# A change to a kernel

A Trainium2 kernel in raw Bass. Each change is traced through the code before it is run; then its result is given, and at the end why.

## The inputs

From the reference program:

~~~python
D_MODEL = 1024
BATCH = 1
SEQ = 256
DEPTH = 2
N_HEADS_A = 8
HEAD_DIM_A = 64
D_A = N_HEADS_A * HEAD_DIM_A
ATTN_PATTERNS = ((128, 1), (512, 4), (2048, 16))
ATTN_BLOCK = 128
NUM_BUCKETS = 32
MAX_DISTANCE = 2048
N_HEADS_M = 4
HEAD_DIM_M = 128
D_M = N_HEADS_M * HEAD_DIM_M
CONV_K = 4
MLSTM_CHUNK = 128
P_IN = 3 * D_A + 2 * D_M
D_FF = 2816
N_EXPERTS = 8
TOP_K = 2
D_FF_E = 3584
N_DENSE = (DEPTH + 1) // 2
N_MOE = DEPTH // 2
ALPHA = (2.0 * DEPTH) ** 0.25
BETA = (8.0 * DEPTH) ** -0.25
LN_EPS = 1e-5
CONV_CH = D_MODEL // 4
CONV_WIDTH = 31
MOBA_HEADS = 4
MOBA_HEAD_DIM = D_MODEL // 16
MOBA_WIDTH = MOBA_HEADS * MOBA_HEAD_DIM
MOBA_BLOCK = 256
MOBA_TOPK = 3
MOBA_Q_CHUNK = 64
GLA_HEADS = 4
GLA_WIDTH = D_MODEL // 2
GLA_DV = GLA_WIDTH // GLA_HEADS
GLA_DK = GLA_DV // 2
GLA_GATE_RANK = 16
GLA_TAU = 16.0
GLA_CHUNK = 32
MIX_WIDTH = CONV_CH + MOBA_WIDTH + GLA_WIDTH
FFN_CONV_WIDTH = 3
NORM_EPS = 1e-6
NEG_INF = -1e30
COL_A = 2 * CONV_CH
COL_B = 3 * MOBA_WIDTH
def setup_inputs(seed=0):
    out = dict(first_inputs(seed))
    for name, value in second_inputs(seed + 1).items():
        if name != "x":
            out[name + "_2"] = value
    return out
def setup_inputs(seed=0):
    import zlib
    import numpy as np
    out = dict(_drawn_inputs(seed))
    spreads = {}
    factors = {'b_gate': 8.0,
     'conv_b': 2.947,
     'm_norm_g': 6.485,
     'router_b': 7.921,
     'conv_b_2': 2.705,
     'conv_ln_b_2': 6.216,
     'gla_gate_b_2': 2.734,
     'ffn_conv_b_2': 3.057}
    for name, (base, spread) in spreads.items():
        noise = np.random.default_rng([zlib.crc32(name.encode()), seed]).standard_normal(out[name].shape)
        drawn = base * np.exp(spread * noise) if base else spread * noise
        out[name] = __import__('jax').numpy.asarray(drawn.astype(out[name].dtype))
    for name, factor in factors.items():
        out[name] = (out[name] * factor).astype(out[name].dtype)
    return out
~~~

## The kernel

This version passes the check below. Parts that the changes do not touch are left out, as marked.

~~~python
from contextlib import ExitStack
import numpy as np
import concourse.bass as bass
from concourse import mybir
ALU = mybir.AluOpType
ACT = mybir.ActivationFunctionType
F32 = mybir.dt.float32
F32R = mybir.dt.float32r
BF16 = mybir.dt.bfloat16
I32 = mybir.dt.int32
AX_X = mybir.AxisListType.X
P = 128
TT = 2
S = TT * P
D = 1024
KC = D // P
HALF = 512
NEG = -1e30
ALPHA = 4.0 ** 0.25
LN_EPS = 1e-5
# ... lines 21 to 27 left out
D_FF = 2816
E_N, D_FF_E = 8, 3584
# ... lines 30 to 40 left out
STEP = 3
FFC = 256
MIX1_UNITS = 27
DENSE_STEPS = D_FF // FFC
MOE_STEPS = D_FF_E // FFC
LAYER1_UNITS = MIX1_UNITS + STEP * DENSE_STEPS
EXPERT_UNITS = STEP * MOE_STEPS
MIX2_UNITS = 15
# ... lines 49 to 54 left out
QUARTERS = ((0, 0), (0, 1), (1, 0), (1, 1))
# ... lines 56 to 64 left out
FROW = 32
# ... lines 66 to 71 stand in the diff
GATE_COL = 2304
# ... lines 73 to 78 left out
def constants():
# ... lines 80 to 86 left out
    count = (((dist >= 0) & (dist <= 128)).astype(np.float32) + ((dist >= 0) & (dist % 4 == 0))
# ... lines 88 to 109 left out
class Count:
    def __init__(self, const, terms=()):
        self.const, self.terms = const, tuple(terms)
    def __add__(self, n):
        if isinstance(n, Count):
            return Count(self.const + n.const, self.terms + n.terms)
        return Count(self.const + n, self.terms)
    def __mul__(self, n):
        return Count(self.const * n, [(r, k * n) for r, k in self.terms])
    def loop(self, register, step):
        return Count(self.const, self.terms + ((register, step),))
    def value(self, scale=1, plus=0):
        out = self.const * scale + plus
        for register, k in self.terms:
            out = register * (k * scale) + out
        return out
    def turns(self, ring):
        assert all(k % ring == 0 for _, k in self.terms)
        return Count(self.const // ring, [(r, k // ring) for r, k in self.terms])
# ... lines 129 to 138 left out
    shape = list(ap.shape)
    shape[axis] = n
    return ap.to_broadcast(shape)
def build(nc, A, out):
    ctx = ExitStack()
    with ctx:
        def sb(name, shape, dt=F32, scope=None):
            return (scope or ctx).enter_context(nc.sbuf_tensor(name, shape, dt))
        S_ = Signals(nc, ctx)
# ... lines 148 to 152 left out
        xT_hi = sb("xT_hi", [P, KC, S], F32R)
        xT_lo = sb("xT_lo", [P, KC, S], F32R)
# ... lines 155 to 160 left out
        zeros = sb("zeros", [32, HALF], BF16)
        stat = sb("stat", [P, 192])
        norm_gb = sb("norm_gb", [P, 2, D])
# ... lines 164 to 221 left out
                hT_hi = sb("hT_hi", [P, 2, 2, S], F32R, scope=s)
                hT_lo = sb("hT_lo", [P, 2, 2, S], F32R, scope=s)
# ... lines 224 to 240 left out
        with ExitStack() as b2:
# ... lines 242 to 247 left out
                xn = sb("xn", [P, TT, D], scope=s)
# ... lines 249 to 276 left out
            with ExitStack() as s:
# ... lines 278 to 282 left out
                h2_hi = sb("h2_hi", [P, 2, 2, S], F32R, scope=s)
                h2_lo = sb("h2_lo", [P, 2, 2, S], F32R, scope=s)
# ... lines 285 to 287 left out
        ps = ctx.enter_context(nc.psum_tensor("ps", [P, 8, HALF], F32))
# ... lines 289 to 291 left out
        F1 = {"h": hf, "h_ready": S_.h1_ready, "h_hi_ready": S_.h1_hi_ready, "h_lo_ready": S_.h1_lo_ready}
        F2 = {"h": h2f, "h_ready": S_.h2_ready, "h_hi_ready": S_.h2_hi_ready, "h_lo_ready": S_.h2_lo_ready}
        def bank(b, *shape):
            n = int(np.prod(shape))
            v = ps[:, b:b + -(-n // HALF), :].rearrange("p b n -> p (b n)")[:, 0:n]
            if len(shape) == 2:
                v = v.rearrange("p (a b) -> p a b", a=shape[0])
            if len(shape) == 3:
                v = v.rearrange("p (a b c) -> p a b c", a=shape[0], b=shape[1])
            return v
# ... lines 302 to 304 left out
        def _(sp):
# ... lines 306 to 314 left out
            def feed_forward(u, w13, w2, steps):
                hidden = steps * FFC
                def val(j):
                    return w13[:, 0:hidden].rearrange("(k p) (j n) -> p k j n", p=P, n=FFC)[:, :, j, :]
                def gat(j):
                    return w13[:, hidden:2 * hidden].rearrange("(k p) (j n) -> p k j n", p=P, n=FFC)[:, :, j, :]
                def down(j):
                    return w2.rearrange("(j c p) n -> p j c n", p=P, c=2)[:, j, :, :]
                load(u, val(0), UW)
                load(u + 1, gat(0), UW)
                pairs = (steps - 1) // 2
                with sp.Fori(0, pairs) as i:
                    for q in range(2):
                        at = (u + (2 + STEP * q)).loop(i, 2 * STEP)
                        load(at, val(i * 2 + (1 + q)), UW)
                        load(at + 1, gat(i * 2 + (1 + q)), UW)
                        load(at + 2, down(i * 2 + q), UW)
                for j in range(2 * pairs + 1, steps):
                    at = u + (2 + STEP * (j - 1))
                    load(at, val(j), UW)
                    load(at + 1, gat(j), UW)
                    load(at + 2, down(j - 1), UW)
                load(u + (STEP * steps - 1), down(steps - 1), UW)
            def expert_up(e, j, gate):
                c0 = gate * D_FF_E + j * FFC
# ... lines 340 to 394 left out
            with sp.Fori(0, 2) as L:
                u = block2_units(extra).loop(L, LAYER2_UNITS)
                w_in = A["w_in_2"][L]
                for n, c0 in enumerate(IN2_COLS):
                    load(u + n, columns(w_in, c0, 256), UW)
# ... lines 400 to 406 stand in the diff
        def _(pool):
# ... lines 408 to 414 left out
            pool.wait_ge(S_.bias_stored, 16)
# ... lines 416 to 422 stand in the diff
                row(CONV_B_COL, 4, A["conv_b"][L].rearrange("(c p) -> c p", p=P))
# ... lines 424 to 427 left out
                for at, g in ((0, 4), (FROW, 0)):
                    pool.dma_start(w_if[:, :, at:at + 4], A["w_if"][L].rearrange("(c p) g -> p c g", p=P)[:, :, g:g + 4])\
                        .then_inc(S_.p1_loaded, 16)
# ... lines 431 to 437 stand in the diff
                with pool.If(L == 0):
                    pool.nop()
# ... lines 440 to 452 stand in the diff
                p2(rows2[0:62, 0, :], A["conv_w_2"][L].rearrange("k (c p) -> (k c) p", p=P))
# ... lines 454 to 473 left out
                for k in POOL_TAPS[1:]:
                    pool.drain()
                    m = pool.tensor_tensor(conv_part, conv_part, tap2[:, k % 2], ALU.add)
# ... lines 477 to 483 stand in the diff
            def unit_parts(u, k, n):
                pe.wait_ge(S_.lo_ready, u.value(plus=RAW + 1))
                slot = u.const % SPL
                return [w[:, slot, 0:k * n].rearrange("p (k n) -> p k n", k=k) for w in (w_hi, w_lo)]
            def product(out, lhs, rhs, first, last):
# ... lines 489 to 499 stand in the diff
                        between()
                m.then_inc(S_.unit_used, 1)
            def project_tok(u, outs, chunks, n):
                w = unit_parts(u, len(chunks), n)
                for t in range(TT):
                    for k, c in enumerate(chunks):
                        m = product(outs[t], [v[:, t * P:(t + 1) * P] for v in c], [v[:, k, :] for v in w],
                                    k == 0, k == len(chunks) - 1)
                m.then_inc(S_.unit_used, 1)
# ... lines 509 to 536 stand in the diff
                    for c in range(2):
                        for t in range(TT):
                            for h in range(2):
                                m = pe_sum(ps[:, 2 * t + h, :], [v[:, odd, c, t * P:(t + 1) * P] for v in (hh, hl)],
                                           [v[:, c, h * HALF:(h + 1) * HALF] for v in w])
# ... lines 542 to 560 stand in the diff
                def blocks(h):
# ... lines 562 to 582 left out
            def to_T(src, done, first):
                for b in range(2):
                    o = bank(first + b, 2, TT, P)
                    for c in range(2):
                        for t in range(TT):
                            m = pe.transpose(o[:, c, t, :], src(t, 2 * b + c), ident)
                    m.then_inc(done, 1)
            def mixer1(L, u):
# ... lines 591 to 599 stand in the diff
                def values():
                    pe.wait_ge(S_.p1_loaded, L * 96 + 96)
                    pe.sem_inc(S_.pe_passed, 1)
# ... lines 603 to 687 left out
                def branch(at, chunks, b):
                    w = unit_parts(at, 4, HALF)
                    for c in range(4):
                        for k in range(4):
                            m = product(bank(b, 4, S)[:, c, :], [v[:, k, c * P:(c + 1) * P] for v in w], chunks[k], k == 0, k == 3)
# ... lines 693 to 701 stand in the diff
                pe.transpose(ps[:, 7, 0:ROWS1], rows1[:], ident[0:ROWS1, 0:ROWS1]).then_inc(S_.p1_cols_psum, 1)
                T(2)
# ... lines 704 to 733 left out
                for m_, (kind, c) in enumerate(MERGE_UNITS):
# ... lines 735 to 750 left out
                    else:
                        if (kind, c) == ("m", 0):
                            pe.wait_ge(S_.yT_lo_ready, L * 4 + 4)
                        if (kind, c) == ("m", 1):
# ... lines 755 to 761 stand in the diff
                    parts = unit_parts(u + 22, KC, w)
                    for half in range(2):
                        pe.wait_ge(S_.xT_lo_ready, L * 12 + (6 + 2 * half))
                        for t in range(TT):
                            for k in range(4 * half, 4 * half + 4):
# ... lines 767 to 778 stand in the diff
# ... lines 779 to 785 left out
            def experts(extra):
# ... lines 787 to 793 left out
                def up(at, half):
                    w = unit_parts(at, KC, FFC)
                    for k in range(KC):
                        m = product(ps[:, (6, 2)[half], 0:FFC], [v[:, k, :] for v in (xg_hi, xg_lo)],
                                    [v[:, k, :] for v in w], k == 0, k == KC - 1)
                    m.then_inc(S_.unit_used, 1)
# ... lines 800 to 804 left out
                def down(at, n, first=False, last=False):
                    pe.wait_ge(S_.heT_lo_ready, n.value(plus=1))
                    w = unit_parts(at, 2, D)
                    for c in range(2):
                        for h in range(2):
                            m = product(ps[:, 4 + h, :], [v[:, 0, 0, c * P:(c + 1) * P] for v in (hT_hi, hT_lo)],
                                        [v[:, c, h * HALF:(h + 1) * HALF] for v in w], first and c == 0, last and c == 1)
                    m.then_inc(S_.unit_used, 1)
# ... lines 813 to 880 left out
                pe.wait_ge(S_.put_ready, item.value(plus=2))
                pe.wait_ge(S_.eo_lo_ready, item.value(plus=2))
                pe.wait_ge(S_.y_added, item.value(4, 1))
# ... lines 884 to 901 stand in the diff
# ... lines 902 to 1003 left out
# ... lines 1004 to 1014 stand in the diff
# ... lines 1015 to 1017 left out
# ... lines 1018 to 1026 stand in the diff
                    experts(pe.value_load(extra_sb[0:1, 0:1], min_val=0, max_val=1))
            extra = pe.value_load(extra_sb[0:1, 0:1], min_val=0, max_val=1)
# ... lines 1029 to 1036 stand in the diff
                act.wait_ge(raw_landed[u.const % RAW], u.turns(RAW).value(16, 16))
                act.wait_ge(S_.unit_used, u.value(plus=1))
                act.activation(w_hi[:, u.const % SPL, 0:width], raw[:, u.const % RAW, 0:width], ACT.Copy)\
                   .then_inc(S_.hi_ready, 1)
            def split_next(u):
                for n in range(AHEAD):
# ... lines 1043 to 1052 stand in the diff
                    act.activation(dst[:, 2 * b:2 * b + 2, :], bank(first + b, 2, S), ACT.Copy).then_inc(done, 1)
            def square_root(ready, done, count, v):
                act.wait_ge(ready, count)
                act.activation(v, v, ACT.Sqrt).then_inc(done, 1)
            def feed_forward(u, steps, count, hh, sig, gated):
                def step(j, at, odd, dyn, first):
                    if not first:
                        split(at + 1)
                        split(at + 2)
                    gated(at, odd, dyn, at + (2 if first else 3))
                    act.wait_ge(sig["h_ready"], dyn.value(plus=3))
                    act.activation(hh[:, odd], sig["h"][:, odd].rearrange("p (c n) -> p c n", c=2), ACT.Copy)\
                       .then_inc(sig["h_hi_ready"], 1)
                step(0, u, 0, count, True)
                pairs = (steps - 1) // 2
                with act.Fori(0, pairs) as i:
                    for q in range(2):
                        step(None, (u + (2 + STEP * q)).loop(i, 2 * STEP), (1 + q) % 2, (count + (1 + q)).loop(i, 2), False)
                for j in range(2 * pairs + 1, steps):
                    step(j, u + (2 + STEP * (j - 1)), j % 2, count + j, False)
# ... lines 1073 to 1077 left out
            def conv2(at, odd, dyn, after):
                act.wait_ge(S_.h2_ready, dyn.value(plus=1))
                used(at)
                act.activation(u_a[:, odd, :, 2:], bank(4 + 2 * odd, 2, S), ACT.Copy).then_inc(S_.ua_ready, 1)
                split(after)
                used(at + 1)
                act.activation(u_g[:, odd, :, 2:], bank(5 + 2 * odd, 2, S), ACT.Copy).then_inc(S_.ug_ready, 1)
                act.wait_ge(S_.ca_ready, dyn.value(plus=1))
                act.activation(c_a[:, odd], c_a[:, odd], ACT.Silu).then_inc(S_.silu2_ready, 1)
            def mixer1(L, u):
# ... lines 1088 to 1094 stand in the diff
                act.wait_ge(S_.p1_cols_psum, L + 1)
                act.activation(cols1[:], ps[:, 7, 0:ROWS1], ACT.Copy).then_inc(S_.p1_cols_ready, 1)
# ... lines 1097 to 1161 left out
                for m_, (kind, c) in enumerate(MERGE_UNITS):
# ... lines 1163 to 1170 left out
                    if m_ == 7:
                        for c_ in range(HM):
                            act.wait_ge(S_.yT_psum, L * 4 + 3 + c_ // 2)
                            m = act.activation(yM_hi[:, c_, :], bank(4, HM, S)[:, c_, :], ACT.Copy,
                                               scale=cols1[:, GAIN_M_COL + c_:GAIN_M_COL + c_ + 1])
# ... lines 1176 to 1187 left out
                for b in range(4):
                    act.wait_ge(S_.merged_ready, L * 4 + b + 1)
                    act.activation(xT_hi[:, 2 * b:2 * b + 2, :], ga[:, 2 * b:2 * b + 2, :], ACT.Copy).then_inc(S_.xT_hi_ready, 1)
                for n, (c0, w) in enumerate(WO_UNITS):
# ... lines 1192 to 1198 stand in the diff
                act.wait_ge(S_.rexp_in, 1)
                act.activation(rt[:, 0], rt[:, 0], ACT.Exp).then_inc(S_.rexp_out, 1)
            def experts(extra):
                def tokens(item):
                    act.wait_ge(S_.xg_psum, item.value(plus=1))
                    for b in range(2):
                        act.activation(xg_hi[:, 4 * b:4 * b + 4, :], bank(b, 4, P), ACT.Copy).then_inc(S_.xg_hi_ready, 1)
# ... lines 1206 to 1250 left out
                expert_out(at)
# ... lines 1252 to 1258 stand in the diff
                out(0)
                act.activation(avT[:, :, CW - 1:], bank(0, 2, S), ACT.Copy).then_inc(S_.proj2_out, 1)
# ... lines 1261 to 1263 left out
                act.activation(cols2[:], ps[:, 7, 0:250], ACT.Copy).then_inc(S_.p2_cols_ready, 1)
# ... lines 1265 to 1317 left out
                act.activation(yA_hi[:, 0:2, :], cvT[:], ACT.Copy).then_inc(S_.yT2_hi_ready, 1)
# ... lines 1319 to 1321 left out
                for q in range(2):
                    act.wait_ge(S_.oc_ready, L * 2 + (q + 1))
                    act.activation(yM_hi[:, 2 * q:2 * q + 2, :], oc[:, 2 * q:2 * q + 2, :], ACT.Copy).then_inc(S_.yT2_hi_ready, 1)
# ... lines 1325 to 1331 stand in the diff
            act.activation(bvec[:], ps[0:HA, 0, 0:BUCKET_W], ACT.Copy).then_inc(S_.bvec_ready, 1)
# ... lines 1333 to 1356 left out
        def _(dve):
            def split(u, width=UW):
                dve.wait_ge(S_.hi_ready, u.value(plus=RAW + 1))
                dve.tensor_tensor(w_lo[:, u.const % SPL, 0:width], raw[:, u.const % RAW, 0:width],
                                  w_hi[:, u.const % SPL, 0:width].bitcast(F32), ALU.subtract).then_inc(S_.lo_ready, 1)
            def split_next(u):
                for n in range(AHEAD):
# ... lines 1364 to 1374 stand in the diff
                    dve.wait_ge(ready, count + b + 1)
                    dve.tensor_tensor(dst[:, 2 * b:2 * b + 2, :], bank(first + b, 2, S), hi[:, 2 * b:2 * b + 2, :].bitcast(F32),
# ... lines 1377 to 1423 stand in the diff
                        split(at + 1)
                        split(at + 2)
                    hidden(at, odd, dyn, at + (2 if first else 3))
                    dve.wait_ge(sig["h_hi_ready"], dyn.value(plus=1))
                    dve.tensor_tensor(hl[:, odd], sig["h"][:, odd].rearrange("p (c n) -> p c n", c=2),
                                      hh[:, odd].bitcast(F32), ALU.subtract).then_inc(sig["h_lo_ready"], 1)
                step(u, 0, count, True)
                pairs = (steps - 1) // 2
                with dve.Fori(0, pairs) as i:
                    for q in range(2):
                        step((u + (2 + STEP * q)).loop(i, 2 * STEP), (1 + q) % 2, (count + (1 + q)).loop(i, 2), False)
                for j in range(2 * pairs + 1, steps):
                    step(u + (2 + STEP * (j - 1)), j % 2, count + j, False)
# ... lines 1437 to 1445 left out
            def convolve1(L):
                dve.wait_ge(S_.proj1_out, L * OUT1 + 2)
                dve.wait_ge(S_.p1_cols_ready, L + 1)
                for k in range(CONV_K):
                    for c in range(HM):
                        src, w = xmT[:, c, k:k + S], cols1[:, 4 * k + c:4 * k + c + 1]
# ... lines 1452 to 1458 left out
            def mixer1(L, u):
# ... lines 1460 to 1467 left out
                def negative_max(sc, mx):
                    dve.drain()
                    dve.reduce_max(mx, sc, AX_X)
                    dve.drain()
# ... lines 1472 to 1478 stand in the diff
                split(u + 4)
# ... lines 1480 to 1606 left out
                low(3)
# ... lines 1608 to 1617 stand in the diff
                dve.drain()
                dve.tensor_tensor(rw_lo[:], rw_raw[:], rw_hi[:].bitcast(F32), ALU.subtract).then_inc(S_.rw_split, 1)
# ... lines 1620 to 1662 left out
            def experts(extra):
# ... lines 1664 to 1729 left out
                for t in range(TT):
# ... lines 1731 to 1740 stand in the diff
# ... lines 1741 to 1874 left out
                for q in range(2):
                    dve.wait_ge(S_.yT2_hi_ready, L * 4 + 3 + q)
                    dve.tensor_tensor(yM_lo[:, 2 * q:2 * q + 2, :], oc[:, 2 * q:2 * q + 2, :],
# ... lines 1878 to 1892 stand in the diff
                    def columns(src, dst, first):
# ... lines 1894 to 1911 left out
                    dve.wait_ge(S_.silu2_ready, dyn.value(plus=1))
# ... lines 1913 to 1917 left out
            dve.tensor_tensor(sel[:], ident[0:FROW + 4, FROW:FROW + 4], ident[0:FROW + 4, 0:HM], ALU.subtract)
# ... lines 1919 to 1925 stand in the diff
                mixer1(L, Count(0).loop(L, LAYER1_UNITS))
# ... lines 1927 to 1938 stand in the diff
                u = block2_units(extra).loop(L, LAYER2_UNITS)
                mixer2(L, u)
                at = u + MIX2_UNITS
                feed_forward(at, DENSE_STEPS, Count(0).loop(L, DENSE_STEPS), h2_hi, h2_lo, F2, conv_ffn(L))
                with dve.If(L == 0):
# ... lines 1944 to 1954 stand in the diff
# ... lines 1955 to 1966 left out
~~~

## The check

Each version is built for the chip and then run in the instruction-level simulator with its race detector on. The run must end, and the outputs must be finite and agree with the reference within bounds. A version can fail by a data race, a semaphore race, a deadlock, NaN or inf, wrong values, a read of memory that it has not written, or a refusal by the build. The simulator fills memory that was never written with NaN and refuses most reads of bytes that still belong to an earlier tile.

## Change 1, to the kernel above

~~~diff
--- before.py
+++ after.py
@@ -66,6 +66,7 @@
 ROWS1 = 40
 CONV_B_COL, GATE_B_COL, GAIN_M_COL = 16, 20, 36
 WO_UNITS = ((0, 256), (256, 256), (512, 256), (768, 128), (896, 128))
+SUM_BANKS = ((0, 5), (1, 1), (2, 2), (3, 3), (4, 4))
 assert 10 + len(MERGE_UNITS) + len(WO_UNITS) == MIX1_UNITS
 IN1_COLS = (6, 7, 0, 1, 2, 3, 4, 5, 8, 9)
 IN2_COLS = (0, 256, 512, 768, 1024, 1280, 1536, 1792, 2048, 2320, 2576)
@@ -400,7 +401,7 @@
                 for n in range(4):
                     load(u + (11 + n), columns(A["w_out_2"][L], 256 * n, 256), UW)
                 feed_forward(u + MIX2_UNITS, A["ffn_w_up_2"][L], A["ffn_w_down_2"][L], DENSE_STEPS)
-            sp.wait_ge(S_.result_ready, 1)
+            sp.wait_ge(S_.result_ready, 2)
             sp.dma_start(out[0].rearrange("(t p) d -> p t d", p=P), xn[:]).then_inc(S_.result_stored, 16)
             sp.wait_ge(S_.result_stored, 16)
         @block.gpsimd
@@ -416,7 +417,7 @@
             pool.dma_start(shifted[:], bass.AP(tensor=bias_rows.tensor, offset=0, ap=[[1, P], [BUCKET_W, HA], [1, S]]))\
                 .then_inc(S_.bias_loaded, 16)
             with pool.Fori(0, 2) as L:
-                pool.wait_ge(S_.xn_ready, L * 2 + 1)
+                pool.wait_ge(S_.xn_ready, L * 4 + 2)
                 pool.sem_inc(S_.pool_passed, 1)
                 row = lambda at, n, v: pool.dma_start(rows1[at:at + n, :], v).then_inc(S_.p1_rows_loaded, 16)
                 row(0, 16, A["conv_w"][L].rearrange("k (c p) -> (k c) p", p=P))
@@ -431,7 +432,7 @@
                     pool.dma_start(b_if[at:at + 4, :], A["b_if"][L][g:g + 4].unsqueeze(1)).then_inc(S_.p1_loaded, 16)
                 pool.dma_start(norm_gb[:, 0, :], over(A["ln_g"][L, 0], D)).then_inc(S_.norm_loaded, 16)
                 pool.dma_start(norm_gb[:, 1, :], over(A["ln_b"][L, 0], D)).then_inc(S_.norm_loaded, 16)
-                pool.wait_ge(S_.xn_ready, L * 2 + 2)
+                pool.wait_ge(S_.xn_ready, L * 4 + 4)
                 pool.sem_inc(S_.pool_passed, 1)
                 pool.dma_start(norm_gb[:, 0, :], over(A["ln_g"][L, 1], D)).then_inc(S_.norm_loaded, 16)
                 pool.dma_start(norm_gb[:, 1, :], over(A["ln_b"][L, 1], D)).then_inc(S_.norm_loaded, 16)
@@ -440,13 +441,13 @@
                 with pool.Else():
                     pool.dma_start(rw_raw[:], A["router_w"][0].rearrange("(k p) e -> p k e", p=P)).then_inc(S_.router_loaded, 16)
                     pool.dma_start(rb[:], over(A["router_b"][0], E_N)).then_inc(S_.router_loaded, 16)
-            pool.wait_ge(S_.xn_ready, 5)
+            pool.wait_ge(S_.xn_ready, 10)
             pool.dma_start(cst2[:], A["const2"]).then_inc(S_.const2_loaded, 16)
             with pool.Fori(0, 2) as L:
-                pool.wait_ge(S_.xn_ready, L * 2 + 5)
+                pool.wait_ge(S_.xn_ready, L * 4 + 10)
                 pool.sem_inc(S_.pool_passed, 1)
                 pool.dma_start(norm_gb[:, 0, :], over(A["norm_mix_g_2"][L], D)).then_inc(S_.norm2_loaded, 16)
-                pool.wait_ge(S_.xn_ready, L * 2 + 6)
+                pool.wait_ge(S_.xn_ready, L * 4 + 12)
                 pool.sem_inc(S_.pool_passed, 1)
                 pool.dma_start(norm_gb[:, 0, :], over(A["norm_ffn_g_2"][L], D)).then_inc(S_.norm2_loaded, 16)
                 p2 = lambda dst, src: pool.dma_start(dst, src).then_inc(S_.p2_loaded, 16)
@@ -477,7 +478,7 @@
                     if k + 1 in POOL_TAPS:
                         tap(k + 1, tap2[:, (k + 1) % 2])
                 m.then_inc(S_.conv_part_ready, 1)
-            pool.wait_ge(S_.xn_ready, 9)
+            pool.wait_ge(S_.xn_ready, 18)
             pool.dma_start(norm_gb[:, 0, :], over(A["final_g_2"], D)).then_inc(S_.norm2_loaded, 16)
         @block.tensor
         def _(pe):
@@ -489,11 +490,13 @@
                 pe.matmul(out, lhs[0], rhs[0], start=first, stop=False)
                 pe.matmul(out, lhs[0], rhs[1], start=False, stop=False)
                 return pe.matmul(out, lhs[1], rhs[0], start=False, stop=last)
-            def project_T(u, b, between=None):
+            def project_T(u, b, between=None, xT=None):
                 w = unit_parts(u, KC, 256)
                 o = bank(b, 2, S)
                 for c in range(2):
                     for k in range(KC):
+                        if xT is not None and c == 0 and k % 2 == 0:
+                            pe.wait_ge(S_.xT_lo_ready, xT + k // 2 + 1)
                         m = product(o[:, c, :], [v[:, k, c * P:(c + 1) * P] for v in w],
                                     [v[:, k, :] for v in (xT_hi, xT_lo)], k == 0, k == KC - 1)
                     if between and c == 0:
@@ -509,28 +512,24 @@
             x_chunks = [(xT_hi[:, k, :], xT_lo[:, k, :]) for k in range(KC)]
             yA_chunks = [(yA_hi[:, k, :], yA_lo[:, k, :]) for k in range(4)]
             yM_chunks = [(yM_hi[:, k, :], yM_lo[:, k, :]) for k in range(4)]
-            def transpose_x(src, count):
+            def transpose_x(src, ready, first):
                 for b in range(4):
-                    o = bank(4 + b, 2, TT, P)
+                    if b % 2 == 0:
+                        pe.wait_ge(S_.xn_ready, ready + (b // 2 + 1))
+                        pe.sem_inc(S_.pe_passed, 1)
+                    o = bank(first + b, 2, TT, P)
                     for c in range(2):
                         for t in range(TT):
                             m = pe.transpose(o[:, c, t, :], src[:, t, (2 * b + c) * P:(2 * b + c + 1) * P], ident)
                     m.then_inc(S_.xT_psum, 1)
-                pe.wait_ge(S_.xT_lo_ready, count)
             def open_sums():
                 for b in range(4):
                     pe.matmul(ps[:, b, :], zeros[:, 0:P], zeros[:], start=True, stop=False)
-            def close_sums():
-                for b in range(4):
-                    m = pe.matmul(ps[:, b, :], zeros[:, 0:P], zeros[:], start=False, stop=True)
-                m.then_inc(S_.sums_closed, 1)
-            def feed_forward(u, steps, count, hh, hl, sig):
-                def up(at, b):
-                    project_T(at, b)
-                def step_up(j, at, odd, dyn):
+            def feed_forward(u, steps, count, hh, hl, sig, xT):
+                def step_up(at, odd, dyn, xT=None):
                     pe.wait_ge(sig["h_ready"], dyn.value(plus=1))
-                    up(at, 4 + 2 * odd)
-                    up(at + 1, 5 + 2 * odd)
+                    project_T(at, 4 + 2 * odd, xT=xT)
+                    project_T(at + 1, 5 + 2 * odd)
                 def down(at, odd, dyn):
                     pe.wait_ge(sig["h_lo_ready"], dyn.value(plus=1))
                     w = unit_parts(at, 2, D)
@@ -542,19 +541,28 @@
                     m.then_inc(S_.unit_used, 1)
                 def pe_sum(o, lhs, rhs):
                     return product(o, lhs, rhs, False, False)
-                step_up(0, u, 0, count)
+                def last_down(at, odd, dyn):
+                    pe.wait_ge(sig["h_lo_ready"], dyn.value(plus=1))
+                    w = unit_parts(at, 2, D)
+                    for q, (t, h) in enumerate(QUARTERS):
+                        for c in range(2):
+                            m = product(ps[:, 2 * t + h, :], [v[:, odd, c, t * P:(t + 1) * P] for v in (hh, hl)],
+                                        [v[:, c, h * HALF:(h + 1) * HALF] for v in w], False, c == 1)
+                        m.then_inc(S_.sums_closed if q < 3 else S_.unit_used, 1)
+                step_up(u, 0, count, xT)
+                open_sums()
                 pairs = (steps - 1) // 2
                 with pe.Fori(0, pairs) as i:
                     for q in range(2):
                         at = (u + (2 + STEP * q)).loop(i, 2 * STEP)
                         j = (count + (1 + q)).loop(i, 2)
-                        step_up(None, at, (1 + q) % 2, j)
+                        step_up(at, (1 + q) % 2, j)
                         down(at + 2, q, j + -1)
                 for j in range(2 * pairs + 1, steps):
                     at = u + (2 + STEP * (j - 1))
-                    step_up(j, at, j % 2, count + j)
+                    step_up(at, j % 2, count + j)
                     down(at + 2, (j - 1) % 2, count + (j - 1))
-                down(u + (STEP * steps - 1), (steps - 1) % 2, count + (steps - 1))
+                last_down(u + (STEP * steps - 1), (steps - 1) % 2, count + (steps - 1))
             def attention(L, heads, sc, pT, v, names, pT_bank, out_bank):
                 s_psum, s_ready, s_pv = names
                 w = 64
@@ -591,9 +599,9 @@
                 def bank_free(g):
                     if g >= 2:
                         pe.wait_ge(S_.proj1_out, L * OUT1 + (g - 1))
-                def T(n):
+                def T(n, xT=None):
                     bank_free(n)
-                    project_T(u + n, n % 2)
+                    project_T(u + n, n % 2, xT=xT)
                 def tok(n):
                     bank_free(n)
                     project_tok(u + n, [bank(n % 2, TT, 256)[:, t, :] for t in range(TT)], x_chunks, 256)
@@ -693,9 +701,8 @@
                         if c == 1:
                             m.then_inc(S_.branch_psum, 1)
                     m.then_inc(S_.unit_used, 1)
-                pe.wait_ge(S_.xn_ready, L * 2 + 1)
-                transpose_x(x, L * 12 + 4)
-                T(0)
+                transpose_x(x, L * 4, 4)
+                T(0, L * 12)
                 T(1)
                 pe.wait_ge(S_.p1_rows_loaded, L * 64 + 64)
                 pe.sem_inc(S_.pe_passed, 1)
@@ -755,7 +762,7 @@
                             pe.wait_ge(S_.gated_ready, L + 1)
                         branch(at, yA_chunks if kind == "a" else yM_chunks, BRANCH_BANK[kind, c])
                 for n, (c0, w) in enumerate(WO_UNITS):
-                    o = [ps[:, 2 * t + c0 // HALF, c0 % HALF:c0 % HALF + w] for t in range(TT)]
+                    o = [bank(SUM_BANKS[n][t], TT, w)[:, t, :] for t in range(TT)]
                     if n:
                         project_tok(u + (22 + n), o, x_chunks, w)
                         continue
@@ -767,12 +774,13 @@
                                 m = product(o[t], [v[:, t * P:(t + 1) * P] for v in x_chunks[k]], [v[:, k, :] for v in parts],
                                             k == 0, k == KC - 1)
                     m.then_inc(S_.unit_used, 1)
-                pe.wait_ge(S_.xn_ready, L * 2 + 2)
-                transpose_x(x, L * 12 + 12)
+                transpose_x(x, L * 4 + 2, 0)
             def router():
                 pe.wait_ge(S_.rw_split, 1)
                 for t in range(TT):
                     for k in range(KC):
+                        if t == 0 and k % 2 == 0:
+                            pe.wait_ge(S_.xT_lo_ready, 12 + (9 + k // 2))
                         m = product(ps[:, 4, 8 * t:8 * t + 8], [v[:, k, t * P:(t + 1) * P] for v in (xT_hi, xT_lo)],
                                     [v[:, k, :] for v in (rw_hi, rw_lo)], k == 0, k == KC - 1)
                 m.then_inc(S_.logits_psum, 1)
@@ -884,18 +892,17 @@
                 for q in range(4):
                     scatter(q, q)
             def mixer2(L, u):
-                pe.wait_ge(S_.xn_ready, L * 2 + 6)
-                transpose_x(xn, L * 8 + 28)
+                transpose_x(xn, L * 4 + 10, 4)
                 def bank_free(n):
                     if n >= 4:
                         pe.wait_ge(S_.proj2_out, L * 11 + (n - 3))
                 def tok(n):
                     bank_free(n)
                     project_tok(u + n, [bank(n % 4, TT, 256)[:, t, :] for t in range(TT)], x_chunks, 256)
-                def T(n):
+                def T(n, xT=None):
                     bank_free(n)
-                    project_T(u + n, n % 4)
-                T(0)
+                    project_T(u + n, n % 4, xT=xT)
+                T(0, L * 8 + 24)
                 T(1)
                 pe.wait_ge(S_.p2_loaded, L * 192 + 192)
                 pe.sem_inc(S_.pe_passed, 1)
@@ -1004,11 +1011,9 @@
                 m.then_inc(S_.oscale_psum, 1)
                 pe.wait_ge(S_.yT2_lo_ready, L * 4 + 4)
                 for n in range(4):
-                    o = [ps[:, 2 * t + n // 2, (n % 2) * 256:(n % 2) * 256 + 256] for t in range(TT)]
+                    o = [bank(SUM_BANKS[n][t], TT, 256)[:, t, :] for t in range(TT)]
                     project_tok(u + (11 + n), o, yA_chunks + yM_chunks, 256)
-                pe.wait_ge(S_.xn_ready, L * 2 + 7)
-                transpose_x(xn, L * 8 + 32)
-                open_sums()
+                transpose_x(xn, L * 4 + 12, 0)
             pe.wait_ge(S_.ident_loaded, 16)
             pe.transpose(ps[:, 4, 0:P], ident, ident).then_inc(S_.unit_used, SPL)
             pe.wait_ge(S_.table_loaded, 32)
@@ -1018,9 +1023,7 @@
             with pe.Fori(0, 2) as L:
                 mixer1(L, Count(0).loop(L, LAYER1_UNITS))
                 with pe.If(L == 0):
-                    open_sums()
-                    feed_forward(Count(MIX1_UNITS), DENSE_STEPS, Count(0), hT_hi, hT_lo, F1)
-                    close_sums()
+                    feed_forward(Count(MIX1_UNITS), DENSE_STEPS, Count(0), hT_hi, hT_lo, F1, L * 12 + 8)
                 with pe.Else():
                     router()
                     pe.wait_ge(S_.extra_ready, 1)
@@ -1029,8 +1032,7 @@
             with pe.Fori(0, 2) as L:
                 u = block2_units(extra).loop(L, LAYER2_UNITS)
                 mixer2(L, u)
-                feed_forward(u + MIX2_UNITS, DENSE_STEPS, Count(0).loop(L, DENSE_STEPS), h2_hi, h2_lo, F2)
-                close_sums()
+                feed_forward(u + MIX2_UNITS, DENSE_STEPS, Count(0).loop(L, DENSE_STEPS), h2_hi, h2_lo, F2, L * 8 + 28)
         @block.scalar
         def _(act):
             def split(u, width=UW):
@@ -1043,10 +1045,10 @@
                     split(u + n)
             def used(u):
                 act.wait_ge(S_.unit_used, u.value(plus=SPL + 1))
-            def x_parts(count):
+            def x_parts(count, first):
                 for b in range(4):
                     act.wait_ge(S_.xT_psum, count + b + 1)
-                    act.activation(xT_hi[:, 2 * b:2 * b + 2, :], bank(4 + b, 2, S), ACT.Copy).then_inc(S_.xT_hi_ready, 1)
+                    act.activation(xT_hi[:, 2 * b:2 * b + 2, :], bank(first + b, 2, S), ACT.Copy).then_inc(S_.xT_hi_ready, 1)
             def y_parts(first, dst, psum, count, done):
                 for b in range(2):
                     act.wait_ge(psum, count + b + 1)
@@ -1088,7 +1090,7 @@
                 def out(n, dst, src, func=ACT.Copy):
                     used(u + n)
                     act.activation(dst, src, func).then_inc(S_.proj1_out, 1)
-                x_parts(L * 8)
+                x_parts(L * 8, 4)
                 for n in range(2):
                     split(u + (n + AHEAD))
                     out(n, xmT[:, 2 * n:2 * n + 2, CONV_K - 1:], bank(n, 2, S))
@@ -1192,7 +1194,7 @@
                     k = n + AHEAD
                     split(u + (22 + k), KC * WO_UNITS[k][1] if k < len(WO_UNITS) else UW)
                 layer_norm_root(L * 3 + 2)
-                x_parts(L * 8 + 4)
+                x_parts(L * 8 + 4, 0)
             def layer_norm_root(count):
                 square_root(S_.sqrt_in, S_.sqrt_out, count, stat[:, 120:122])
             def router():
@@ -1252,7 +1254,7 @@
                 split(at + 2)
             def mixer2(L, u):
                 square_root(S_.sqrt2_in, S_.sqrt2_out, L * 5 + 1, stat[:, 120:122])
-                x_parts(L * 8 + 16)
+                x_parts(L * 8 + 16, 4)
                 def out(n):
                     split(u + (n + AHEAD))
                     used(u + n)
@@ -1325,7 +1327,7 @@
                 for n in range(4):
                     split(u + (11 + n + AHEAD))
                 square_root(S_.sqrt2_in, S_.sqrt2_out, L * 5 + 5, stat[:, 120:122])
-                x_parts(L * 8 + 20)
+                x_parts(L * 8 + 20, 0)
             act.wait_ge(S_.ident_loaded, 16)
             act.activation(stat[:, 0:1], ones[:, 0:1], ACT.Copy).then_inc(S_.hi_ready, RAW)
             act.wait_ge(S_.bvec_psum, 1)
@@ -1364,11 +1366,11 @@
                     split(u + n)
             def used(u):
                 dve.wait_ge(S_.unit_used, u.value(plus=SPL + 1))
-            def x_parts(count):
+            def x_parts(count, first):
                 for b in range(4):
                     dve.wait_ge(S_.xT_hi_ready, count + b + 1)
                     hi = xT_hi[:, 2 * b:2 * b + 2, :]
-                    dve.tensor_tensor(xT_lo[:, 2 * b:2 * b + 2, :], bank(4 + b, 2, S), hi.bitcast(F32), ALU.subtract)\
+                    dve.tensor_tensor(xT_lo[:, 2 * b:2 * b + 2, :], bank(first + b, 2, S), hi.bitcast(F32), ALU.subtract)\
                        .then_inc(S_.xT_lo_ready, 1)
             def y_parts(first, dst, hi, ready, count, done):
                 for b in range(2):
@@ -1377,47 +1379,73 @@
                                       ALU.subtract).then_inc(done, 1)
             def col(a, n=1):
                 return stat[:, a:a + n]
-            def add_to_x():
+            def quarter(t, h):
+                return x[:, t, h * HALF:(h + 1) * HALF]
+            def piece_of_x(n, c0, w, scale):
                 for t in range(TT):
-                    dve.scalar_tensor_tensor(x[:, t, :], x[:, t, :], ALPHA, bank(2 * t, D), ALU.mult, ALU.add)
-                dve.drain()
-            def layer_norm(count, norms):
+                    p = x[:, t, c0:c0 + w]
+                    if scale:
+                        dve.scalar_tensor_tensor(p, p, scale, bank(SUM_BANKS[n][t], TT, w)[:, t, :], ALU.mult, ALU.add)
+                    else:
+                        dve.tensor_tensor(p, p, bank(SUM_BANKS[n][t], TT, w)[:, t, :], ALU.add)
+                dve.drain()
+            def mean_square(at, t, c0, w, n):
+                dve.tensor_tensor_reduce(out=xn[:, t, c0:c0 + w], in0=x[:, t, c0:c0 + w], in1=x[:, t, c0:c0 + w], scale=1.0,
+                                         scalar=0.0, op0=ALU.mult, op1=ALU.add, accum_out=col(at + t * n + c0 // w))
+            def layer_norm(count, norms, at, n):
+                dve.drain()
                 for t in range(TT):
-                    for h in range(2):
-                        dve.bn_stats(col(122 + 12 * t + 6 * h, 6), x[:, t, h * HALF:(h + 1) * HALF])
-                dve.drain()
-                for t in range(TT):
-                    dve.bn_aggr(col(146 + 2 * t, 2), col(122 + 12 * t, 12))
-                dve.drain()
-                for t in range(TT):
-                    m = dve.tensor_scalar(col(120 + t), col(147 + 2 * t), LN_EPS, None, ALU.add)
-                m.then_inc(S_.sqrt_in, 1)
+                    dve.bn_aggr(col(146 + 2 * t, 2), col(at + 6 * n * t, 6 * n))
+                dve.drain()
+                dve.tensor_scalar(col(120, 2), stat[:, 147:150:2], LN_EPS, None, ALU.add).then_inc(S_.sqrt_in, 1)
+                dve.wait_ge(S_.norm_loaded, norms)
+                def centred(h):
+                    for t in range(TT):
+                        dve.scalar_tensor_tensor(quarter(t, h), quarter(t, h), col(146 + 2 * t), norm_gb[:, 0, h * HALF:(h + 1) * HALF],
+                                                 ALU.subtract, ALU.mult)
+                def finished(h):
+                    for t in range(TT):
+                        m = dve.scalar_tensor_tensor(quarter(t, h), quarter(t, h), col(120 + t), norm_gb[:, 1, h * HALF:(h + 1) * HALF],
+                                                     ALU.mult, ALU.add)
+                    m.then_inc(S_.xn_ready, 1)
+                centred(0)
                 dve.wait_ge(S_.sqrt_out, count)
                 dve.reciprocal(col(120, 2), col(120, 2))
                 dve.drain()
-                for t in range(TT):
-                    dve.tensor_scalar(x[:, t, :], x[:, t, :], col(146 + 2 * t), col(120 + t), ALU.subtract, ALU.mult)
-                dve.drain()
-                dve.wait_ge(S_.norm_loaded, norms)
-                for t in range(TT):
-                    dve.tensor_tensor(x[:, t, :], x[:, t, :], norm_gb[:, 0, :], ALU.mult)
-                dve.drain()
-                for t in range(TT):
-                    m = dve.tensor_tensor(x[:, t, :], x[:, t, :], norm_gb[:, 1, :], ALU.add)
-                m.then_inc(S_.xn_ready, 1)
-            def rms_norm(count, norms, done):
-                for t in range(TT):
-                    dve.tensor_tensor_reduce(out=xn[:, t, :], in0=x[:, t, :], in1=x[:, t, :], scale=1.0, scalar=0.0,
-                                             op0=ALU.mult, op1=ALU.add, accum_out=col(120 + t))
+                finished(0)
+                centred(1)
+                dve.drain()
+                finished(1)
+            def rms_norm(count, norms, done, at, n):
+                dve.drain()
+                dve.reduce_sum(col(120, 2), col(at, 2 * n).rearrange("p (t n) -> p t n", t=TT), AX_X)
                 dve.drain()
                 dve.tensor_scalar(col(120, 2), col(120, 2), 1.0 / D, RMS_EPS, ALU.mult, ALU.add).then_inc(S_.sqrt2_in, 1)
+                dve.wait_ge(S_.norm2_loaded, norms)
                 dve.wait_ge(S_.sqrt2_out, count)
                 dve.reciprocal(col(120, 2), col(120, 2))
                 dve.drain()
-                dve.wait_ge(S_.norm2_loaded, norms)
-                for t in range(TT):
-                    m = dve.scalar_tensor_tensor(xn[:, t, :], x[:, t, :], col(120 + t), norm_gb[:, 0, :], ALU.mult, ALU.mult)
-                m.then_inc(done, 1)
+                for h in range(2):
+                    for t in range(TT):
+                        m = dve.scalar_tensor_tensor(xn[:, t, h * HALF:(h + 1) * HALF], quarter(t, h), col(120 + t),
+                                                     norm_gb[:, 0, h * HALF:(h + 1) * HALF], ALU.mult, ALU.mult)
+                    m.then_inc(done, 1)
+            def sums_to_x(u, closed, scale, moments):
+                for q, (t, h) in enumerate(QUARTERS):
+                    if q < 3:
+                        dve.wait_ge(S_.sums_closed, closed + (q + 1))
+                    else:
+                        used(u)
+                    if scale:
+                        dve.scalar_tensor_tensor(quarter(t, h), quarter(t, h), scale, ps[:, 2 * t + h, :], ALU.mult, ALU.add)
+                    else:
+                        dve.tensor_tensor(quarter(t, h), quarter(t, h), ps[:, 2 * t + h, :], ALU.add)
+                    dve.drain()
+                    moments(t, h)
+            def half_stats(t, h):
+                dve.bn_stats(col(122 + 12 * t + 6 * h, 6), quarter(t, h))
+            def half_square(t, h):
+                mean_square(122, t, h * HALF, HALF, 2)
             def feed_forward(u, steps, count, hh, hl, sig, hidden):
                 def step(at, odd, dyn, first):
                     if not first:
@@ -1472,7 +1500,7 @@
                     dve.tensor_scalar(mx, mx, -1.0, None, ALU.mult).then_inc(S_.smax1, 1)
                 unit = ones[0:HM, 0:1].to_broadcast([HM, S])
                 dve.memset(xmT[:, :, 0:CONV_K - 1], 0.0)
-                x_parts(L * 12)
+                x_parts(L * 12, 4)
                 split(u + 2)
                 split(u + 3)
                 convolve1(L)
@@ -1608,10 +1636,13 @@
                 for n, (c0, w) in enumerate(WO_UNITS):
                     k = n + AHEAD
                     split(u + (22 + k), KC * WO_UNITS[k][1] if k < len(WO_UNITS) else UW)
-                used(u + (MIX1_UNITS - 1))
-                add_to_x()
-                layer_norm(L * 3 + 2, L * 64 + 32)
-                x_parts(L * 12 + 8)
+                    used(u + (22 + n))
+                    piece_of_x(n, c0, w, ALPHA)
+                    if n != 3:
+                        for t in range(TT):
+                            dve.bn_stats(col(72 + 24 * t + 6 * min(n, 3), 6), x[:, t, c0 + w - 256:c0 + w])
+                layer_norm(L * 3 + 2, L * 64 + 32, 72, 4)
+                x_parts(L * 12 + 8, 0)
             def router():
                 dve.wait_ge(S_.router_loaded, 32)
                 dve.tensor_copy(rw_hi[:], rw_raw[:])
@@ -1731,10 +1762,12 @@
                     dve.scalar_tensor_tensor(x[:, t, :], bank(2 * t, D), gate_of[:, t, bass.ds(item.value(), 1)], y_sum[:, t, :],
                                              ALU.mult, ALU.add)
                 dve.drain()
+                for t, h in QUARTERS:
+                    half_stats(t, h)
             def mixer2(L, u):
-                rms_norm(L * 5 + 1, L * 32 + 16, S_.xn_ready)
+                rms_norm(L * 5 + 1, L * 32 + 16, S_.xn_ready, 122, 2)
                 dve.memset(avT[:, :, 0:CW - 1], 0.0)
-                x_parts(L * 8 + 24)
+                x_parts(L * 8 + 24, 4)
                 for n in (0, 1):
                     split(u + (n + AHEAD))
                 dve.wait_ge(S_.proj2_out, L * 11 + 2)
@@ -1878,15 +1911,15 @@
                                       yM_hi[:, 2 * q:2 * q + 2, :].bitcast(F32), ALU.subtract).then_inc(S_.yT2_lo_ready, 1)
                 for n in range(4):
                     split(u + (11 + n + AHEAD))
-                used(u + 14)
-                for t in range(TT):
-                    dve.tensor_tensor(x[:, t, :], x[:, t, :], bank(2 * t, D), ALU.add)
-                dve.drain()
-                rms_norm(L * 5 + 5, L * 32 + 32, S_.xn_ready)
+                    used(u + (11 + n))
+                    piece_of_x(n, 256 * n, 256, None)
+                    for t in range(TT):
+                        mean_square(72, t, 256 * n, 256, 4)
+                rms_norm(L * 5 + 5, L * 32 + 32, S_.xn_ready, 72, 4)
                 dve.memset(u_a[:, :, :, 0:2], 0.0)
                 dve.memset(u_g[:, :, :, 0:2], 0.0)
                 dve.drain()
-                x_parts(L * 8 + 28)
+                x_parts(L * 8 + 28, 0)
             def conv_ffn(L):
                 def hidden(at, odd, dyn, after):
                     j = Count(dyn.const, dyn.terms[1:]).value() * 2
@@ -1919,7 +1952,7 @@
             dve.memset(stat[:, 1:2], 0.0).then_inc(S_.h1_ready, 2)
             dve.memset(stat[:, 2:3], 0.0).then_inc(S_.h2_ready, 2)
             dve.memset(stat[:, 3:4], 0.0).then_inc(S_.lo_ready, RAW)
-            dve.memset(stat[:, 4:5], 0.0).then_inc(S_.xn_ready, 1)
+            dve.memset(stat[:, 4:5], 0.0).then_inc(S_.xn_ready, 2)
             for n in range(AHEAD):
                 split(Count(n))
             with dve.Fori(0, 2) as L:
@@ -1927,12 +1960,14 @@
                 with dve.If(L == 0):
                     feed_forward(Count(MIX1_UNITS), DENSE_STEPS, Count(0), hT_hi, hT_lo, F1, dense_hidden)
                     split_next(Count(LAYER1_UNITS))
-                    dve.wait_ge(S_.sums_closed, 1)
-                    add_to_x()
+                    sums_to_x(Count(LAYER1_UNITS - 1), 0, ALPHA, half_stats)
                 with dve.Else():
                     router()
                     experts(dve.value_load(extra_sb[0:1, 0:1], min_val=0, max_val=1))
-                layer_norm(L * 3 + 3, L * 64 + 64)
+                layer_norm(L * 3 + 3, L * 64 + 64, 122, 2)
+            dve.drain()
+            for t, h in QUARTERS:
+                half_square(t, h)
             dve.wait_ge(S_.const2_loaded, 16)
             extra = dve.value_load(extra_sb[0:1, 0:1], min_val=0, max_val=1)
             with dve.Fori(0, 2) as L:
@@ -1944,11 +1979,8 @@
                     split_next(at + STEP * DENSE_STEPS)
                 with dve.Else():
                     dve.nop()
-                dve.wait_ge(S_.sums_closed, L + 2)
-                for t in range(TT):
-                    dve.tensor_tensor(x[:, t, :], x[:, t, :], bank(2 * t, D), ALU.add)
-                dve.drain()
-            rms_norm(11, 80, S_.result_ready)
+                sums_to_x(at + (STEP * DENSE_STEPS - 1), L * 3 + 3, None, half_square)
+            rms_norm(11, 80, S_.result_ready, 122, 2)
 _OUTS = [((1, S, D), "float32")]
 def kernel(**inputs):
     import concourse.bacc as _bacc
~~~

### Trace

1. Hunks in order.
 - `SUM_BANKS` is added. SP waits `result_ready` 2. Pool's `xn_ready` counts are doubled.
 - PE: `project_T` takes staged `xT` waits. `transpose_x` waits by half and takes a first bank. `close_sums` goes and `last_down` comes, with `open_sums` after the first `step_up`.
 - PE: projection outputs move to banks 0/5, 1, 2, 3, 4. The router waits in stages.
 - ACT and DVE: `x_parts` takes `first`.
 - DVE: norms run in halves. Residual adds go by piece or quarter. Statistics go to `stat` 72.. or 122... `xn` becomes scratch for squares.

2. `xn_ready` counts. Initial is 2, and each norm now adds 2.
 - Block 1, L=0: PE waits 1, 2 and then 3, 4. L=1: 5, 6 and 7, 8. The norm after the experts makes 10.
 - Block 2, `L * 4 + 10`: 11, 12, then 13, 14. L=1: 15, 16, 17, 18.
 - Pool waits 2, 4, 6, 8, 10, 10, 12, 14, 16, 18. Each is the end of both halves, so `norm_gb` is reloaded only after both halves read it.
 - The last `rms_norm` increments `result_ready` twice and SP waits 2. Closed.

3. `xT_lo_ready` counts. Block 1 adds 12 per layer.
 - T(0) waits L*12+1..4. The feed forward waits 9..12 and the router waits 12+9..12+12.
 - Block 2 begins at 24: T(0) waits 25..28 and the feed forward waits 29..32.
 - At k=0, 2, 4, 6 the wait covers chunks k and k+1, which matches one `x_parts` step. The later c, and the later t in the router, follow all four waits.

4. Can the transposes in banks 0 to 3 meet a reader? They wait for `xn_ready`, which the DVE raises after every `piece_of_x` has read its bank and drained. `open_sums` overwrites banks 0 to 3 only after `step_up(u, 0, count, xT)` passed the fourth `xT_lo_ready`. By then ACT has finished its reads, through `xT_hi_ready`, and DVE has finished too. `open_sums` starts all four banks, and every down product has start False.

5. Projection banks in mixer1. TT*256 fp32 is 512, one bank. Unit 0 interleaves two groups over `half`, so it has bank 0 and bank 5 and neither start clears the other. For units 1 to 4 each t's group finishes before the next starts, which is safe under the zero-region rule of the Trainium skill's PSUM page. DVE reads bank n after `used(u + (22 + n))` while PE writes bank n+1.
 Bank 5 is new at half 0, after `xT_lo_ready` L*12+6. `BRANCH_BANK` is left out, so which branch occupied bank 5 cannot be read. The printed yT tenancy of banks 4 and 5 ends with the wait for `yT_lo_ready` before ("m", 0).
 In mixer2 bank 5 is written after `yT2_lo_ready` L*4+4, the DVE's last increment there.

6. Does `used(u + (22 + n))` in the DVE loop block PE? For n=0 PE needs unit 22's `lo_ready`, split AHEAD units earlier. Unit 22+n waits on no DVE work after that `used`. ACT's `split` waits for units SPL back. No cycle appears.

7. Statistics columns. Mixer1 writes 72+24t+6·min(n,3): t=0 gives 72..95, t=1 gives 96..119, below 120. n=3 is skipped, and n=4 takes x columns 896+128-256=768 to 1024. `bn_aggr` reads 24 columns per row, four equal counts of 256. `half_stats` gives 122..145, as before. `147:150:2` is 147 and 149, the two variances. `mean_square` writes 72..79, and `half_square` writes 122..125. `reduce_sum` over [2, n] gives two sums.

8. Layer norm algebra: (x-mean)*g, then *rstd + b, equals the old form. `centred(0)` follows the drain after `bn_aggr`. `finished(0)` follows the drain after `reciprocal`. `finished(1)` follows another drain. The Trainium skill's Vector engine page says the pipeline flush does not make a same-engine read safe, and here each dependent pair has an explicit drain. `piece_of_x` and `sums_to_x` drain before the moments, and both norms open with a drain.

9. Sums by quarter. `last_down` finishes bank 2t+h per quarter, with stop at c=1. It raises `sums_closed` three times, then `unit_used`. DVE waits 1, 2, 3 and `used(Count(LAYER1_UNITS - 1))`. In block 2 it waits L*3+4..6: 4, 5, 6, then 7, 8, 9. While DVE reads bank 0, PE writes bank 1. Distinct banks, closed.

10. New timing of `xn` writes. `half_square` writes `xn[:, t, ...]` after the first quarter, while PE is still reading `h2_hi` and `h2_lo` at odd 0 for the remaining quarters. `xn` belongs to one scope `s` of b2, and `h2_hi` to a later `with ExitStack() as s`, so their bytes may overlap. Formerly `rms_norm` wrote `xn` only after all sums had closed. Does it overlap? The passing code clears the first two columns of each row of `u_a` and `u_g` right after writing `xn`, before PE has transposed it, so `xn` lies clear of those columns. The five lines before `h2_hi` and those before `xn` are left out, so its place cannot be formed. The suspicion stays open, possible but not shown.

11. The `half_square` before the `const2_loaded` wait also writes `xn`, perhaps over block 1 buffers. By then DVE has read the experts' PE results, and `sqrt_out` follows ACT's earlier work on its queue. Apart from the `value_load`s of `extra_sb`, no printed reader remains.

12. First users of banks in the next mixer. T(0) writes bank 0 after `xT_lo_ready`. On L=0 ACT's read of bank 0 for `bvec` precedes its `x_parts`, which leads to that semaphore. Transposes to 4..7 in mixer2 follow `xn_ready`, after the DVE's hidden-step reads. ACT's copies from banks 4 to 7 were consumed by the same DVE steps.

13. Legality: `scalar_tensor_tensor` has at most one PSUM input, the operands are fp32, and the outputs are in SBUF. The slices keep dim 0 as partitions.

14. Weighing: counts, banks, drains and algebra close on the printed lines. The riskiest new access is the early `xn` scratch write against PE's reads of `h2_hi`/`h2_lo`. It would be a data race if the scopes overlap there, with the hidden occupant of bank 5 as the smaller risk. In the printed lines the former is narrowed by the `u_a` clear, and the latter by the wait for `xT_lo_ready`. The forecast leans to a pass.

Verdict before the run: it passes the check (chance of passing: 66 in 100).

### Result

The version passed the check. It also gave the right result on a Trainium2 chip.

## Why change 1 passed

A near version failed with a data race:

~~~text
RaceCondition: Single-core race (core 0)
READ(x) without proper synchronization with prior op WRITE(x) which is DVE instruction #1093, but this READ is only synchronized with DVE instructions through #1092.
Prior Instruction I-10049 : DVE TensorScalarPtr out=[dt.float32@x_set+512:[[2048, 128], [1, 512]]] in=[dt.float32@x_set+512:[[2048, 128], [1, 512]], dt.float32@stat_set+120:[[192, 128], [1, 1]], dt.float32@norm_gb_set+1536:[[2048, 128], [1, 512]]] op0=AluOpType.mult reverse0=False op1=AluOpType.add reverse1=False apply_transpose=False is_tensor_scalar_addr=False is_scalar_tensor_tensor=True is_tensor_tensor_scan=False negate_second_output=False 
[cut]
~~~

From that version to this one:

~~~diff
--- before.py
+++ after.py
@@ -1966,4 +1966,5 @@
                     experts(dve.value_load(extra_sb[0:1, 0:1], min_val=0, max_val=1))
                 layer_norm(L * 3 + 3, L * 64 + 64, 122, 2)
+            dve.drain()
             for t, h in QUARTERS:
                 half_square(t, h)
~~~

The most fragile place is the seam between the last `layer_norm` of block 1 and the new loop of `half_square(t, h)`. `finished(1)` ends the norm by writing `x[:, t, 512:1024]` for both t, with no drain after it. `half_square(0, 1)` then reads `x[:, 0, 512:1024]`. The added `dve.drain()` before `for t, h in QUARTERS:` orders the two.

The near version lacks only that drain. Its message names a DVE write of `x_set+512`, with `stat_set+120` and `norm_gb_set+1536`, which is `finished(1)` at t=0. The message cuts off the read, which is likely that of `half_square(0, 1)`. The quarter (0, 0) was already covered by the drain after `centred(1)`.

The old kernel squared x after `dve.wait_ge(S_.const2_loaded, 16)`, and Pool issued that load only after `xn_ready` 5, so a semaphore chain ordered the pair. The change moved the squares ahead of that wait.

The deciding rule comes from the message: a DVE read must be synchronised with the earlier DVE write. The Trainium skill's Vector engine page agrees that same-engine order does not make such a read safe. It also says that one intervening DVE op removes the stale read it measured, and here two stand between the pair, so harm on the chip without the drain is unproven and not run.

The trace in hindsight. The forecast was right. Step 8 decided it in general terms, with the drains before the moments and inside the norms, but no step named the drain between `layer_norm` and `half_square`. Step 11 looked at that loop only for its `xn` scratch.

Step 8 is false in "each dependent pair has an explicit drain": the `tensor_scalar` into `col(120, 2)` and the `reciprocal` of it are ordered by `sqrt_in`, the ACT root and `sqrt_out`. Step 1 is false in "`xn` becomes scratch for squares": the old `rms_norm` already wrote its squares to `xn`, and only the time of those writes and their split into pieces and halves are new.

Steps 5 and 10 rested on left-out lines, for `BRANCH_BANK` and the place of `xn` beside `h2_hi`. The pass shows no checker fault in either, and the chip run gave the right result.

To carry over. When reads are moved ahead of a semaphore wait, check whether that wait was what ordered them after earlier writes on the same Vector queue, and whether a drain now stands between them.
